# Final sum of squares of the "mixpost" norm split across the last projection group, and the filler matmuls moved to another PSUM bank

A Trainium2 kernel in raw Bass, reviewed for correctness before it was run.

## The reference

~~~python
import jax, jax.numpy as jnp
from jax import lax
import numpy as np
import math
D_MODEL = 2048
BATCH = 1
SEQ = 256
DEPTH = 2
CHUNK = 64
Q_BLOCK = 128
N_A = DEPTH // 2
N_B = DEPTH - N_A
PLE_DIM = 256
RMS_EPS = 1e-6
NEG_INF = -1e30
SB_HEAD_DIM = 128
SB_HEADS = D_MODEL // SB_HEAD_DIM
SB_WIDTH = SB_HEADS * SB_HEAD_DIM
QK_NOPE_DIM = 128
QK_ROPE_DIM = 64
V_HEAD_DIM = 128
MLA_HEADS = D_MODEL // V_HEAD_DIM
Q_LORA_RANK = D_MODEL // 4
KV_LORA_RANK = D_MODEL // 4
MLA_WIDTH = MLA_HEADS * V_HEAD_DIM
QK_HEAD_DIM = QK_NOPE_DIM + QK_ROPE_DIM
ROPE_THETA = 10000.0
def rms_norm(x, g):
    xf = x.astype(jnp.float32)
    y = xf * lax.rsqrt(jnp.mean(xf * xf, axis=-1, keepdims=True) + RMS_EPS)
    return (y * g.astype(jnp.float32)).astype(x.dtype)
def rope_tables(seq_len):
    inv = 1.0 / (ROPE_THETA ** (jnp.arange(0, QK_ROPE_DIM, 2, dtype=jnp.float32) / QK_ROPE_DIM))
    ang = jnp.arange(seq_len, dtype=jnp.float32)[:, None] * inv[None, :]
    return jnp.cos(ang), jnp.sin(ang)
def apply_rope(t, cos, sin):
    tf = t.astype(jnp.float32)
    t1, t2 = jnp.split(tf, 2, axis=-1)
    return jnp.concatenate([t1 * cos - t2 * sin, t1 * sin + t2 * cos], axis=-1).astype(t.dtype)
def to_blocks(t):
    b, s = t.shape[:2]
    t = t.reshape((b, s // Q_BLOCK, Q_BLOCK) + t.shape[2:])
    return jnp.moveaxis(t, 1, 0)
def from_blocks(t):
    t = jnp.moveaxis(t, 0, 1)
    return t.reshape((t.shape[0], t.shape[1] * t.shape[2]) + t.shape[3:])
def stick_breaking_attention(q, k, v):
    s_len, dh = q.shape[1], q.shape[-1]
    scale = dh ** -0.5
    kpos = jnp.arange(s_len)
    def one_block(args):
        i, qi = args
        qpos = i * Q_BLOCK + jnp.arange(Q_BLOCK)
        z = jnp.einsum('bqhd,bkhd->bhqk', qi, k, preferred_element_type=jnp.float32) * scale
        strict = kpos[None, :] < qpos[:, None]
        log_keep = jnp.where(strict, jax.nn.log_sigmoid(-z), 0.0)
        later = lax.cumsum(log_keep, axis=3, reverse=True) - log_keep
        w = jnp.where(strict, jnp.exp(jax.nn.log_sigmoid(z) + later), 0.0)
        return jnp.einsum('bhqk,bkhd->bqhd', w.astype(v.dtype), v)
    out = lax.map(one_block, (jnp.arange(s_len // Q_BLOCK), to_blocks(q)))
    return from_blocks(out)
def mla_attention(q_nope, q_rope, k_nope, k_rope, v):
    s_len = q_nope.shape[1]
    scale = QK_HEAD_DIM ** -0.5
    kchunk = jnp.arange(s_len) // CHUNK
    def one_block(args):
        i, qn, qr = args
        qchunk = (i * Q_BLOCK + jnp.arange(Q_BLOCK)) // CHUNK
        s = (jnp.einsum('bqhd,bkhd->bhqk', qn, k_nope, preferred_element_type=jnp.float32)
             + jnp.einsum('bqhr,bkr->bhqk', qr, k_rope, preferred_element_type=jnp.float32)) * scale
        s = jnp.where(kchunk[None, :] <= qchunk[:, None], s, NEG_INF)
        prob = jax.nn.softmax(s, axis=-1)
        return jnp.einsum('bhqk,bkhd->bqhd', prob.astype(v.dtype), v)
    out = lax.map(one_block, (jnp.arange(s_len // Q_BLOCK), to_blocks(q_nope), to_blocks(q_rope)))
    return from_blocks(out)
def mixer_a(h, w_in, w_out):
    b, s, _ = h.shape
    q, k, v, g = jnp.split(h @ w_in, 4, axis=-1)
    heads = lambda t: t.reshape(b, s, SB_HEADS, SB_HEAD_DIM)
    o = stick_breaking_attention(heads(q), heads(k), heads(v)).reshape(b, s, SB_WIDTH)
    return (o * jax.nn.silu(g)) @ w_out
def shared_kv(x, kv_norm, w_dkv, kv_latent_norm, w_uk, w_uv, cos, sin):
    b, s, _ = x.shape
    ckv, k_rope = jnp.split(rms_norm(x, kv_norm) @ w_dkv, [KV_LORA_RANK], axis=-1)
    ckv = rms_norm(ckv, kv_latent_norm)
    k_nope = (ckv @ w_uk).reshape(b, s, MLA_HEADS, QK_NOPE_DIM)
    v = (ckv @ w_uv).reshape(b, s, MLA_HEADS, V_HEAD_DIM)
    k_rope = apply_rope(k_rope, cos, sin)
    return k_nope, k_rope, v
def mixer_b(h, kv, w_in, q_latent_norm, w_uq, w_out, cos, sin):
    b, s, _ = h.shape
    k_nope, k_rope, v = kv
    cq, g = jnp.split(h @ w_in, [Q_LORA_RANK], axis=-1)
    q = (rms_norm(cq, q_latent_norm) @ w_uq).reshape(b, s, MLA_HEADS, QK_HEAD_DIM)
    q_nope, q_rope = jnp.split(q, [QK_NOPE_DIM], axis=-1)
    q_rope = apply_rope(q_rope, cos[:, None, :], sin[:, None, :])
    o = mla_attention(q_nope, q_rope, k_nope, k_rope, v).reshape(b, s, MLA_WIDTH)
    return (o * jax.nn.silu(g)) @ w_out
def residual_update(x, out, g_post, p_i, w_pp, w_pg):
    x = x + rms_norm(out, g_post)
    return x + (p_i @ w_pp) * jax.nn.sigmoid(x @ w_pg)
def first_inputs(seed: int = 0) -> dict:
    key = jax.random.key(seed)
    ks = jax.random.split(key, 17)
    def w(k, shape, fan_in):
        return jax.random.normal(k, shape, jnp.float32) * fan_in ** -0.5
    def gain(k, shape):
        return 1.0 + 0.05 * jax.random.normal(k, shape, jnp.float32)
    return {
        "x": jax.random.normal(ks[0], (BATCH, SEQ, D_MODEL), jnp.float32),
        "p": jax.random.normal(ks[1], (DEPTH, BATCH, SEQ, PLE_DIM), jnp.float32),
        "norm_pre": gain(ks[2], (DEPTH, D_MODEL)),
        "norm_post": gain(ks[3], (DEPTH, D_MODEL)),
        "w_in_a": w(ks[4], (N_A, D_MODEL, 4 * SB_WIDTH), D_MODEL),
        "w_out_a": w(ks[5], (N_A, SB_WIDTH, D_MODEL), SB_WIDTH),
        "w_in_b": w(ks[6], (N_B, D_MODEL, Q_LORA_RANK + MLA_WIDTH), D_MODEL),
        "q_latent_norm": gain(ks[7], (N_B, Q_LORA_RANK)),
        "w_uq": w(ks[8], (N_B, Q_LORA_RANK, MLA_HEADS * QK_HEAD_DIM), Q_LORA_RANK),
        "w_out_b": w(ks[9], (N_B, MLA_WIDTH, D_MODEL), MLA_WIDTH),
        "kv_norm": gain(ks[10], (D_MODEL,)),
        "w_dkv": w(ks[11], (D_MODEL, KV_LORA_RANK + QK_ROPE_DIM), D_MODEL),
        "kv_latent_norm": gain(ks[12], (KV_LORA_RANK,)),
        "w_uk": w(ks[13], (KV_LORA_RANK, MLA_HEADS * QK_NOPE_DIM), KV_LORA_RANK),
        "w_uv": w(ks[14], (KV_LORA_RANK, MLA_WIDTH), KV_LORA_RANK),
        "w_ple_proj": w(ks[15], (DEPTH, PLE_DIM, D_MODEL), PLE_DIM),
        "w_ple_gate": w(ks[16], (DEPTH, D_MODEL, D_MODEL), D_MODEL),
    }
def first_block(x, p, norm_pre, norm_post, w_in_a, w_out_a, w_in_b, q_latent_norm, w_uq, w_out_b,
              kv_norm, w_dkv, kv_latent_norm, w_uk, w_uv, w_ple_proj, w_ple_gate):
    cos, sin = rope_tables(x.shape[1])
    for i in range(N_A):
        out = mixer_a(rms_norm(x, norm_pre[i]), w_in_a[i], w_out_a[i])
        x = residual_update(x, out, norm_post[i], p[i], w_ple_proj[i], w_ple_gate[i])
    kv = shared_kv(x, kv_norm, w_dkv, kv_latent_norm, w_uk, w_uv, cos, sin)
    for j in range(N_B):
        i = N_A + j
        out = mixer_b(rms_norm(x, norm_pre[i]), kv, w_in_b[j], q_latent_norm[j], w_uq[j], w_out_b[j], cos, sin)
        x = residual_update(x, out, norm_post[i], p[i], w_ple_proj[i], w_ple_gate[i])
    return x
DEPTH_2 = 1
MIX_WIDTH = D_MODEL
ATTN_WIDTH = MIX_WIDTH // 2
CONV_WIDTH = MIX_WIDTH - ATTN_WIDTH
N_HEADS = 8
HEAD_DIM = ATTN_WIDTH // N_HEADS
QK_DIM = HEAD_DIM // 2
CONV_K = 3
D_FF = ((8 * D_MODEL + 3 * 256 - 1) // (3 * 256)) * 256
N_BUCKETS = 32
MAX_DISTANCE = 128
NORM_EPS = 1e-6
SUBLN_EPS = 1e-5
IN_COLS = 3 * ATTN_WIDTH + 3 * CONV_WIDTH
def rms_norm_2(x, g, eps=NORM_EPS):
    xf = x.astype(jnp.float32)
    y = xf * lax.rsqrt(jnp.mean(xf * xf, axis=-1, keepdims=True) + eps)
    return (y * g.astype(jnp.float32)).astype(x.dtype)
def rel_bucket(dist):
    n = jnp.maximum(dist, 0)
    max_exact = N_BUCKETS // 2
    nf = jnp.maximum(n, max_exact).astype(jnp.float32)
    large = max_exact + (jnp.log(nf / max_exact) / math.log(MAX_DISTANCE / max_exact)
                         * (N_BUCKETS - max_exact)).astype(jnp.int32)
    large = jnp.minimum(large, N_BUCKETS - 1)
    return jnp.where(n < max_exact, n, large)
def diff_attention(q, k, v, lam, rel_bias):
    b, s = q.shape[0], q.shape[1]
    nb = s // Q_BLOCK
    scale = QK_DIM ** -0.5
    k_pos = jnp.arange(s, dtype=jnp.int32)
    q_blocks = q.reshape(b, nb, Q_BLOCK, N_HEADS, 2, QK_DIM).transpose(1, 0, 2, 3, 4, 5)
    starts = jnp.arange(nb, dtype=jnp.int32) * Q_BLOCK
    def block(args):
        q_blk, start = args
        q_pos = start + jnp.arange(Q_BLOCK, dtype=jnp.int32)
        dist = q_pos[:, None] - k_pos[None, :]
        bias = jnp.transpose(rel_bias[rel_bucket(dist)], (2, 0, 1)).astype(jnp.float32)
        logits = jnp.einsum('bqhcd,bkhcd->bhcqk', q_blk, k).astype(jnp.float32) * scale
        logits = logits + bias[None, :, None]
        logits = jnp.where(dist >= 0, logits, -jnp.inf)
        p = jax.nn.softmax(logits, axis=-1)
        w = (p[:, :, 0] - lam * p[:, :, 1]).astype(v.dtype)
        return jnp.einsum('bhqk,bkhe->bqhe', w, v)
    o = lax.map(block, (q_blocks, starts))
    return o.transpose(1, 0, 2, 3, 4).reshape(b, s, N_HEADS, HEAD_DIM)
def short_conv(h, w):
    return lax.conv_general_dilated(
        h, w[:, None, :].astype(h.dtype), window_strides=(1,),
        padding=[(CONV_K - 1, 0)], dimension_numbers=('NWC', 'WIO', 'NWC'),
        feature_group_count=h.shape[-1])
def second_inputs(seed: int = 0) -> dict:
    key = jax.random.key(seed)
    ks = jax.random.split(key, 20)
    f32 = jnp.float32
    nrm = lambda k, shape, s: jax.random.normal(k, shape, f32) * s
    gain = lambda k, shape: 1.0 + 0.05 * jax.random.normal(k, shape, f32)
    return {
        "x": jax.random.normal(ks[0], (BATCH, SEQ, D_MODEL), f32),
        "w_in": nrm(ks[1], (DEPTH_2, D_MODEL, IN_COLS), D_MODEL ** -0.5),
        "w_out": nrm(ks[2], (DEPTH_2, MIX_WIDTH, D_MODEL), MIX_WIDTH ** -0.5),
        "lambda_q1": nrm(ks[3], (DEPTH_2, QK_DIM), 0.1),
        "lambda_k1": nrm(ks[4], (DEPTH_2, QK_DIM), 0.1),
        "lambda_q2": nrm(ks[5], (DEPTH_2, QK_DIM), 0.1),
        "lambda_k2": nrm(ks[6], (DEPTH_2, QK_DIM), 0.1),
        "subln_gain": gain(ks[7], (DEPTH_2, HEAD_DIM)),
        "conv_w": nrm(ks[8], (DEPTH_2, CONV_K, CONV_WIDTH), CONV_K ** -0.5),
        "conv_norm_gain": gain(ks[9], (DEPTH_2, CONV_WIDTH)),
        "rel_bias": nrm(ks[10], (N_BUCKETS, N_HEADS), 0.5),
        "w_gate": nrm(ks[11], (DEPTH_2, D_MODEL, D_FF), D_MODEL ** -0.5),
        "w_up": nrm(ks[12], (DEPTH_2, D_MODEL, D_FF), D_MODEL ** -0.5),
        "w_down": nrm(ks[13], (DEPTH_2, D_FF, D_MODEL), D_FF ** -0.5),
        "norm_mix_pre": gain(ks[14], (DEPTH_2, D_MODEL)),
        "norm_mix_post": gain(ks[15], (DEPTH_2, D_MODEL)),
        "norm_ffn_pre": gain(ks[16], (DEPTH_2, D_MODEL)),
        "norm_ffn_post": gain(ks[17], (DEPTH_2, D_MODEL)),
    }
def second_block(x, w_in, w_out, lambda_q1, lambda_k1, lambda_q2, lambda_k2, subln_gain,
              conv_w, conv_norm_gain, rel_bias, w_gate, w_up, w_down,
              norm_mix_pre, norm_mix_post, norm_ffn_pre, norm_ffn_post):
    b, s, _ = x.shape
    A, C = ATTN_WIDTH, CONV_WIDTH
    split_at = [A, 2 * A, 3 * A, 3 * A + C, 3 * A + 2 * C]
    for l in range(DEPTH_2):
        lambda_init = 0.8 - 0.6 * math.exp(-0.3 * l)
        hn = rms_norm_2(x, norm_mix_pre[l])
        proj = hn @ w_in[l]
        q, k, v, gate_b, gate_c, hc = jnp.split(proj, split_at, axis=-1)
        q = q.reshape(b, s, N_HEADS, 2, QK_DIM)
        k = k.reshape(b, s, N_HEADS, 2, QK_DIM)
        v = v.reshape(b, s, N_HEADS, HEAD_DIM)
        lam = (jnp.exp(jnp.sum(lambda_q1[l].astype(jnp.float32) * lambda_k1[l].astype(jnp.float32)))
               - jnp.exp(jnp.sum(lambda_q2[l].astype(jnp.float32) * lambda_k2[l].astype(jnp.float32)))
               + lambda_init)
        a = diff_attention(q, k, v, lam, rel_bias)
        a = rms_norm_2(a, subln_gain[l], SUBLN_EPS) * (1.0 - lambda_init)
        a = a.reshape(b, s, A)
        c = gate_b * short_conv(gate_c * hc, conv_w[l])
        c = rms_norm_2(c, conv_norm_gain[l])
        mix = jnp.concatenate([a, c], axis=-1) @ w_out[l]
        x = x + rms_norm_2(mix, norm_mix_post[l])
        hn = rms_norm_2(x, norm_ffn_pre[l])
        f = (jax.nn.silu(hn @ w_gate[l]) * (hn @ w_up[l])) @ w_down[l]
        x = x + rms_norm_2(f, norm_ffn_post[l])
    return x
def setup_inputs(seed=0):
    out = dict(first_inputs(seed))
    for name, value in second_inputs(seed + 1).items():
        if name != "x":
            out[name + "_2"] = value
    return out
def reference(
    x, p, norm_pre, norm_post, w_in_a, w_out_a, w_in_b, q_latent_norm, w_uq, w_out_b, kv_norm,
    w_dkv, kv_latent_norm, w_uk, w_uv, w_ple_proj, w_ple_gate, w_in_2, w_out_2, lambda_q1_2,
    lambda_k1_2, lambda_q2_2, lambda_k2_2, subln_gain_2, conv_w_2, conv_norm_gain_2, rel_bias_2,
    w_gate_2, w_up_2, w_down_2, norm_mix_pre_2, norm_mix_post_2, norm_ffn_pre_2,
    norm_ffn_post_2,
):
    x = first_block(
        x, p, norm_pre, norm_post, w_in_a, w_out_a, w_in_b, q_latent_norm, w_uq, w_out_b,
        kv_norm, w_dkv, kv_latent_norm, w_uk, w_uv, w_ple_proj, w_ple_gate,
    )
    return second_block(
        x, w_in_2, w_out_2, lambda_q1_2, lambda_k1_2, lambda_q2_2, lambda_k2_2, subln_gain_2,
        conv_w_2, conv_norm_gain_2, rel_bias_2, w_gate_2, w_up_2, w_down_2, norm_mix_pre_2,
        norm_mix_post_2, norm_ffn_pre_2, norm_ffn_post_2,
    )
_drawn_inputs = setup_inputs
def setup_inputs(seed=0):
    import zlib
    import numpy as np
    out = dict(_drawn_inputs(seed))
    spreads = {}
    factors = {'lambda_q2_2': 8.0,
     'lambda_k2_2': 8.0,
     'subln_gain_2': 31.068,
     'conv_norm_gain_2': 22.538,
     'norm_ffn_post_2': 2.675,
     'lambda_q1_2': 64.0,
     'lambda_k1_2': 8.0}
    for name, (base, spread) in spreads.items():
        noise = np.random.default_rng([zlib.crc32(name.encode()), seed]).standard_normal(out[name].shape)
        drawn = base * np.exp(spread * noise) if base else spread * noise
        out[name] = __import__('jax').numpy.asarray(drawn.astype(out[name].dtype))
    for name, factor in factors.items():
        out[name] = (out[name] * factor).astype(out[name].dtype)
    return out
~~~

## The kernel before

This version failed with a data race:

~~~text
PsumBankConflict: PSUM bank conflict (core 0): Activation READ(ps) and the earlier PE WRITE(ps) both use PSUM bank 6, partitions 0-31, and nothing orders them: the earlier instruction is PE instruction #7878 and engine Activation is only synchronized with PE instructions through #7868. Two engines may not access one 2048-byte PSUM bank within the same 32-partition quadrant at the same time, reads included and whether or not their bytes overlap (here partitions 0-127 on PE and 0-127 on Activation): the bank is one single-ported RAM per partition and the hardware does not arbitrate. On trn2 the NEFF runs to completion and NRT reports TRAINIUM_NC_ERROR_TYPE_PSUM_COLLISION (NRT_EXEC_COMPLETED_WITH_ERR, code 1004), a colliding read can return corrupted data and a colliding Activation or DVE write is mostly dropped; measured for every pairing of a PE write, an Activation read or write and a DVE read or write in one block, clean across quadrants and across banks. Order the two with a semaphore wait, or put them on different banks. (neuron-cc's scheduler fences such pairs, in a pass concourse does not run; Tile serializes the accesses to each PSUM bank.)
Prior Instruction I-8828 :  PE Matmult out=[dt.float32@ps_set+3328:[[4096, 128], [1, 128]]] in=[dt.float32@CS_92_set+768:[[1408, 128], [1, 128]], dt.float32@CS_92_set+384:[[1408, 128], [1, 128]]] start_tensor_calc=True stop_tensor_calc=True tile_size=(128, 128) tile_position=(0, 0) 
[cut]
~~~

Parts that the change does not touch are left out, as marked.

~~~python
import itertools
import math
from collections import deque
from contextlib import ExitStack
from dataclasses import dataclass, field
import numpy as np
import concourse.bass as bass
from concourse import mybir
F32 = mybir.dt.float32
F32R = mybir.dt.float32r
BF16 = mybir.dt.bfloat16
ALU = mybir.AluOpType
ACT = mybir.ActivationFunctionType
AX = mybir.AxisListType
P = 128
S = 256
D = 2048
KD = D // P
ROWS = [("pre0", 16), ("pre1", 16), ("mixpre", 16), ("post0", 16), ("post1", 16), ("kv", 16), ("mixpost", 16),
        ("ffnpre", 16), ("ffnpost", 16), ("ckv", 4), ("cq", 4), ("cw0", 8), ("cw1", 8), ("cw2", 8), ("cn", 8),
        ("sub", 1)]
GCOL = {n: sum(r for _, r in ROWS[:i]) for i, (n, r) in enumerate(ROWS)}
NROW2 = sum(r for _, r in ROWS) - P
NRAW = 3
NSPL = 4
AHEAD = 4
CH = 1024
CONST = ["ident", "flip", "tri", "ones", "perm", "mask", "cos", "sin", "negones"]
CW = {"cos": 256, "sin": 256}
NCST = sum(CW.get(n, P) for n in CONST)
OUTB = ((0, 4), (4, 4), (8, 4), (12, 2), (14, 2))
OUTB2 = ((0, 4), (4, 2), (6, 4), (10, 4), (14, 2))
RESB = ((0, 1), (1, 1)) + tuple((c, 2) for c in range(2, KD, 2))
YPARTS = ((0, 0, 1024), (0, 1024, 2048), (1, 0, 1024), (1, 1024, 1536), (1, 1536, 2048))
APART = (("mixpost", 7),)
XPARTS = ((0, 2), (2, 4), (4, 8), (8, 12), (12, 16))
QBLOCKS = ((0, P), (P, 384))
class Signals:
    def __init__(self):
        self.count, self.when, self.final = {}, {}, False
    def begin(self, final):
        self.count, self.final = {}, final
    def ev(self, sem, *names, by=1):
# ... lines 44 to 101 left out
class Plan:
# ... lines 103 to 139 left out
    def splits(self, upto):
# ... lines 141 to 143 left out
        while self.split_lo <= min(upto - 1, self.total - 1):
            self.put("split_lo", self.split_lo)
            self.split_lo += 1
    def begin(self, g, banks=None):
        nb = 2 if g.natural else (g.nt + 1) // 2 * (1 if g.one else 2)
        g.banks = banks or self.take(nb)
# ... lines 150 to 152 left out
        self.groups[g.name] = g
    def feed(self, g):
        ci = g.fed
        ks = g.kts[ci:ci + (1 if ci < g.ones else g.per)]
# ... lines 157 to 173 left out
        self.turn(self.bg)
    def rest(self, g):
        while g.fed < len(g.kts):
            self.feed(g)
# ... lines 178 to 187 left out
def build(nc, a, cst, onehot, gains, lams, out):
    ctx = ExitStack()
    with ctx:
        BASE = 16512
# ... lines 192 to 200 left out
        H = sb("H", [P, KD, 2 * S], F32R)
        R1 = pos[0]
        O = at_("O", [P, KD, 2 * S], F32R, R1)
        SL = [R1 + 32768 + 18432 * s for s in range(2)]
# ... lines 205 to 209 left out
        T = at_("T", [P, KD, S], F32, SL[0])
        PP = at_("PP", [P, KD, S], F32, SL[1])
        RAWL = {"ckv": at_("RAWL0", [P, 4, S], F32, SL[1]), "cq": at_("RAWL1", [P, 4, S], F32, SL[0])}
        GC = at_("GC", [P, 4, S], F32, SL[0] + 12288)
        CT = [at_(f"CT{m}", [P, 4, S], F32, SL[1 - m] + 12288 * (1 - m)) for m in range(2)]
        XNAT = at_("XNAT", [P, 2, D], F32, BASE + 16384)
        GROW = at_("GROW", [P, D], F32, BASE + 32768)
        ACTS = at_("ACTS", [P, 24, 2 * S], F32R, R1)
        T2 = at_("T2", [P, 2, D], F32, R1 + 49152)
        SG = at_("SG", [P, 4, S], F32, R1 + 65536)
        XN = at_("XN", [P, 2, D], F32, SL[0])
        GN = at_("GN", [P, 2, P], F32, SL[1])
        OH = at_("OH", [32, 384], F32, SL[1] + 1024)
        RB = at_("RB", [32, 8], F32, SL[1] + 2560)
        MR = at_("MR", [1, 384], F32, SL[1] + 2592)
        BV = at_("BV", [8, 384], F32, SL[1] + 4128)
        LM = at_("LM", [1, 4, 64], F32, SL[1] + 5664)
        LP = at_("LP", [1, 2, 64], F32, SL[1] + 6688)
        LS = at_("LS", [1, 8], F32, SL[1] + 7200)
        NG = at_("NG", [P, 2, P], F32, SL[1] + 7232)
        pos[0] = R1 + 69632
        L1 = pos[0]
        CKV = sb("CKV", [P, 4, 2 * S], F32R)
        CQ = sb("CQ", [P, 4, 2 * S], F32R)
        RT = at_("RT", [P, 8, S], F32, L1)
        KR = sb("KR", [P, S])
        PN = sb("PN", [P, 2, S])
        RAW = sb("RAW", [P, NRAW, CH])
        WH = sb("WH", [P, NSPL, CH], F32R)
        WL = sb("WL", [P, NSPL, CH], F32R)
        CS = sb("CS", [P, NCST])
# ... lines 241 to 246 left out
        GAIN = sb("GAIN", [P, 256])
        NLAM = sb("NLAM", [P, 3])
        EPS = sb("EPS", [P, 1])
        TMP = [sb(f"TMP{i}", [P, 2, S]) for i in range(2)]
        SQ = sb("SQ", [P, 2, S])
        ACC = sb("ACC", [P, 2, S])
        RSX = sb("RSX", [P, S])
        RS = sb("RS", [P, S])
        RC = sb("RC", [P, 2])
        F1 = sb("F1", [P, 2, 384])
        F2 = sb("F2", [P, 2, 384])
        RV, RW = SQ[:, 0, :], SQ[:, 1, :]
        SM = sb("SM", [P, 16])
        TMPG = [sb(f"TMPG{i}", [P, 2, S]) for i in range(2)]
        if pos[0] > 229344:
            raise ValueError(f"SBUF over by {pos[0] - 229344}")
        ps = ctx.enter_context(nc.psum_tensor("ps", [P, 8, 512], F32))
        bvd = nc.dram_tensor("bvd", (8, 384), F32, kind="Internal").ap()
        def sem(name):
            return ctx.enter_context(nc.semaphore(name))
# ... lines 267 to 300 left out
        LASTSQ = {"pre0": 7, "post0": 7, "kv": 7, "ckv": 1, "cq": 1, "post1": 7, "mixpre": 7, "conv": 3,
                  "mixpost": 7, "ffnpre": 7}
        NDIM = {"ckv": 512, "cq": 512, "conv": 1024}
        def ordered(total):
# ... lines 305 to 307 left out
            def task(*units):
                return deque(u if isinstance(u, tuple) else (None, u) for u in units)
            def do(kind, *args, makes=(), frees=(), bank=()):
                def unit():
                    pl.put(kind, *args, *[pl.bank.get(b) for b in bank], makes=makes)
# ... lines 313 to 320 left out
            def xfetch(c):
                return do("xfetch", c, makes=[("xcopy", c)], bank=[4 + c // 2 % 2],
                          frees=[(4 + c // 2 % 2, ("xcopy", c))])
            def xgain(c):
# ... lines 325 to 329 left out
            def rstd(norm, cols=False, b=6):
                units = [do("ones", norm, b, bank=[b], frees=[(b, ("rs", norm))]), do("rstd", norm, b,
                                                                                      makes=[("rs", norm)])]
                return units
            def rcols(norm):
                return do("rcols", norm, bank=[7], frees=[(7, ("rc", norm))], makes=[("rc", norm)])
            pl.put("idle", 2, "first")
            do("gain0", bank=[7], frees=[(7, ("gain0",))])()
            pl.put("idle", 3, "first")
            xfetch(0)()
            pl.put("idle", 2, "first")
            xfetch(2)()
            pl.put("idle", 4, "first")
            xgain(0)()
            pl.splits(1)
# ... lines 345 to 351 left out
            setup = [(("sqx",), None), None, both(*rstd("pre0")), None, None, None, rcols("pre0"),
                     do("gain1", bank=[7], frees=[(7, ("gain1",))]), do("consts"),
                     do("biasrow", bank=[6], frees=[(6, ("biasrow",))], makes=[("bv",)]),
                     do("lam_dot"), None,
                     do("lam_all", bank=[7], frees=[(7, ("lam",))], makes=[("lam",)]),
                     do("ptiles", 0, bank=[7], frees=[(7, ("ptr", 0))], makes=[("p", 0)])]
            pl.bg.append(task(*setup))
            def att_a(p):
                h0 = 2 * p
                return task(
                    do("a_scores", p, bank=[6, 7]), do("a_exp", p), None, do("a_soft", p), None, None,
                    do("a_cum", p), None, None,
                    do("a_pv", p, makes=[("pv", "A", p)]),
# ... lines 365 to 369 left out
                g = Group(name, w, c0, 4, K16, H, h, dst=dst, war=war, **kw)
                pl.dense(g)
                pl.evict(g)
            for j in range(4):
                s = j % 2
                if j >= 2:
                    pl.need(("o0", 4 * (j - 2) + 3))
                war = (("pv", "A", 2 * j - 3),) if j >= 2 else ()
                if j == 1:
                    pl.need(("p", 0))
                    war = (("lam",), ("in", "bv"), ("gain1",), ("consts",))
                norm = "pre0" if j else ""
                head(f"q{j}", 512 * j, qT[s], war, scale=P ** -0.5, norm=norm, late=not j,
                     ones=0 if j else 2)
                head(f"k{j}", D + 512 * j, kT[s], war, norm=norm, late=not j)
                pl.need(("rc", "pre0"))
                head(f"v{j}", 2 * D + 512 * j, Vn[s], war, natural=True, norm="pre0")
                if j == 0:
                    pl.put("late_scale", "q0", "pre0", False)
                    pl.put("late_scale", "k0", "pre0", False)
                pl.bg.append(att_a(2 * j))
                pl.bg.append(att_a(2 * j + 1))
                head(f"g{j}", 3 * D + 512 * j, gT[s], war, norm="pre0", silu=True)
                pl.made.add(("g", "A", j))
            pl.h_read = pl.last_chunk()
            def outproj(name, src, kts, xs, x, dst, norm):
                gs = [Group(f"{name}{n_}", src, P * t0, nt, kts, xs, x, per=8 // nt, dst=dst[:, t0:t0 + nt, :],
                            lead=n_ == 1, solo=(norm, t0 // 2) in APART) for n_, (t0, nt) in enumerate(blocks_of(norm))]
                for n_, (t0, nt) in enumerate(blocks_of(norm)):
                    g = gs[n_]
                    if norm != "mixpost" or n_ > 1:
                        pl.dense(g)
                    elif n_ == 0:
                        pl.begin(g)
                        pl.begin(gs[1])
                        for _ in range(2):
                            pl.feed(g)
                            pl.feed(g)
                            pl.feed(gs[1])
                    if norm == "mixpost" and n_ < 2:
                        pl.rest(g)
                    pl.evict(g)
                    for i in range(t0 // 2, (t0 + nt) // 2):
                        pl.put("square", norm, i)
                        if i and (norm, i) not in APART:
                            pl.put("addsq", norm, i)
                        if (norm, i) not in APART:
                            pl.put("tgain", norm, i)
            def residual(norm, war, made):
                units = []
                for n_, (c, n) in enumerate(RESB):
                    u = [do("res", norm, c, n, war)]
                    if n_:
                        c0, n0 = RESB[n_ - 1]
                        u.append(do("res_low", norm, c0, n0, makes=[(*made, c0 + q) for q in range(n0)]))
                    units.append(both(*u))
                units.append(do("res_low", norm, KD - 2, 2, makes=[(*made, KD - 2), (*made, KD - 1)]))
                return units
            def tail(l, w_out, xs, x, wpp, wpg, nextnorm):
                norm = f"post{l}"
                outproj(f"out{l}_", w_out, K16, xs, x, T, norm)
                pl.o_read = pl.last_chunk()
                pl.drain(pl.bg)
                def pp(m, banks=None):
                    g = Group(f"pp{l}_{m}", wpp, 512 * m, 4, [0, 1], CQ, ("ptile", l), dst=PP[:, 4 * m:4 * m + 4, :],
                              war=(("pv", "AB"[l], 7),), one=True)
                    pl.dense(g, banks)
                    return g
# ... lines 438 to 453 left out
                def gated(m):
# ... lines 455 to 458 left out
                    pl.fg.append(task(do("gupd", l, m), do("next", l, m, 0, war, makes=made[0]),
                                      do("next", l, m, 1, war, makes=[*made[1], ("next", l, m, 1)])))
                pl.begin(gates[0], early)
                pl.begin(gates[1], late)
                for _ in range(8):
                    pl.feed(gates[0])
                    pl.feed(gates[1])
                gated(0)
                gated(1)
# ... lines 468 to 519 left out
            for j in range(4):
# ... lines 521 to 524 left out
                K4 = [0, 1, 2, 3]
                def groupb(name, src, xs, x, dst, kts=K4, **kw):
                    g = Group(f"{name}b{j}", src, kw.pop("c0", 512 * j), kw.pop("nt", 4), kts, xs, x, dst=dst, **kw)
                    pl.dense(g)
# ... lines 529 to 623 left out
            for n_ in range(4):
                pl.feed(g0)
                pl.feed(g0)
                if n_ == 3:
                    pl.evict(g0)
                pl.feed(u0[0])
            pl.evict(u0[0])
            pl.dense(u0[1])
            pl.evict(u0[1])
            pl.need(("rs", "ffnpre"))
            pl.put("late_scale", "fg0", "ffnpre", True)
            for g in u0:
                pl.put("late_scale", g.name, "ffnpre", False)
            up(0, 0)
            prev = ("up", 0)
            for part, (f0, f1) in enumerate(((0, 6), (6, 11))):
                for f in range(max(f0, 1), f1):
                    g = Group(f"fg{f}", wg, 512 * f, 4, K16, H, ("h3",), dst=SG, norm="ffnpre", silu=True,
                              war=(("up", f - 1),), lead=f in (1, 6))
                    pl.dense(g)
                    pl.need(("up", f - 1, 1))
                    pl.evict(g)
                    g = Group(f"fu{f}", wu, 512 * f, 4, K16, H, ("h3",), tmp=True, norm="ffnpre",
                              war=(("up", f - 1),))
                    pl.dense(g)
                    pl.evict(g)
                    up(f, f0)
                if part == 0:
                    for m in range(4):
                        g = Group(f"dn0_{m}", wdn, 512 * m, 4, list(range(24)), ACTS, ("a", 0), natural=True,
                                  dst=T2[:, :, 512 * m:512 * m + 512])
                        pl.dense(g)
# ... lines 656 to 659 left out
            for m in range(4):
                units += [None, do("rows", m, bank=[6, 7]), None,
                          do("rows_out", m, frees=[(b, ("rowed", m)) for b in (6, 7)])]
            pl.bg.append(task(*units))
            for m in range(4):
                g = Group(f"dn1_{m}", wdn, 512 * m, 4, list(range(24, 44)), ACTS, ("a24",), natural=True, k0=24)
                pl.dense(g)
                pl.put("down", m)
                for b in g.banks:
                    pl.bank[b] = ("free", g.name, 0)
            pl.drain(pl.bg)
            pl.put("last_norm")
            pl.put("finish")
            return pl
        n_chunks = len(ordered(0).chunks)
        plan = ordered(n_chunks)
        steps, groups, chunks = plan.steps, plan.groups, plan.chunks
        INRSX = ("pre0", "kv", "mixpre", "ffnpre")
        XHIGH = {"post0": O, "post1": O, "mixpost": H}
        def normed(norm):
            return RSX if norm in INRSX else RS
        def sq_source(norm, i):
            if norm == "pre0":
                return tiles(xT, 2 * i), ("xcopy", 2 * i)
            if norm in ("post0", "post1", "mixpost"):
                out_ = {"post0": "out0_", "post1": "out1_", "mixpost": "out2_"}[norm]
                n_, t0 = next((n_, t0) for n_, (t0, nt) in enumerate(blocks_of(norm)) if t0 <= 2 * i < t0 + nt)
                return tiles(T, 2 * i), ("sum", f"{out_}{n_}", i - t0 // 2)
            if norm == "kv":
                return tiles(xT, 2 * i), ("xnew", 0, 2 * i)
            if norm == "mixpre":
                return tiles(xT, 2 * i), ("xnew", 1, 2 * i)
            if norm in ("ckv", "cq"):
                return tiles(RAWL[norm], 2 * i), ("ready", norm, i)
            if norm == "conv":
                return tiles(CT[i // 2], 2 * (i % 2)), ("cmix", i // 2, i % 2)
            return tiles(xT, 2 * i), ("xres", "mixpost", max(2 * i, 1))
        def slot_of(kind, p):
            return (p // 2) % 2, 2 * (p % 2)
        def rope_tiles(which):
            return [KR[:, :]] if which == "kr" else [qR[which % 2][:, i, :] for i in range(2)]
        def tensor_engine(e):
            pe = Waits(e)
            def mm(o, l, r, start=False):
                return e.matmul(o, l, r, start=start, stop=True, skip_group_check=True)
            def idle(n, when):
                l, r = (TMPG[1][:, 0, 0:P], TMPG[1][:, 1, 0:P]) if when == "first" else (C["ones"], C["cos"][:, 0:P])
                for _ in range(n):
                    mm(ps[:, 6, S:384], l, r, True)
            def tr(o, i):
                idn = C["ident"] if i.shape[0] == P else C["ident"][0:i.shape[0], 0:i.shape[0]]
                return e.transpose(o, i, idn)
            def chunk(i, name, ci, ks, part):
                g = groups[name]
                n = len(ks) * g.nt * P
                hi = WH[:, i % NSPL, 0:n].rearrange("p (c n) -> p c n", c=len(ks))
                lo = WL[:, i % NSPL, 0:n].rearrange("p (c n) -> p c n", c=len(ks))
                first, last = ci == 0, i == g.chunks[-1]
                pe.wait_ge(at("lo", i))
                if g.natural:
                    b = g.banks[0]
                    if first and part == 0:
                        for q in g.banks:
                            if g.bank_war[q]:
                                pe.wait_ge(at(*g.bank_war[q]))
                    for j, k in list(enumerate(ks))[part * len(ks) // 2:(part + 1) * len(ks) // 2]:
                        pe.wait_ge(at(*g.x, k))
                        kx = k - g.k0
                        for t in range(2):
                            xh = g.xs[:, kx, t * P:(t + 1) * P]
                            xl = g.xs[:, kx, S + t * P:S + (t + 1) * P]
                            mm(ps[:, b + t, :], xh, hi[:, j, :], first and j == 0)
                            mm(ps[:, b + t, :], xh, lo[:, j, :])
                            m = mm(ps[:, b + t, :], xl, hi[:, j, :])
                    if part:
                        m.then_inc(*ev(dense_done, ("used", i), *([("full", name, 0)] if last else [])))
                    return
                js, ts_ = range(len(ks)), range(g.nt)
                slow = not last and (g.slow or not first)
                order = list(itertools.product(js, ts_)) if slow else [(j, t) for t in ts_ for j in js]
                for j, t in order[part * len(order) // 2:(part + 1) * len(order) // 2]:
                    b, k = g.banks[t // 2 if g.one else t], ks[j]
                    if first and j == 0 and g.bank_war[b]:
                        pe.wait_ge(at(*g.bank_war[b]))
                    pe.wait_ge(at(*g.x, k))
                    if first and g.lead and j == 0 and t == 0:
                        mm(ps[:, b, 0:S], C["ones"], C["cos"], True)
                    wh, wl = hi[:, j, t * P:(t + 1) * P], lo[:, j, t * P:(t + 1) * P]
                    if g.solo:
                        o = ps[:, b, 0:S]
                        mm(o, wh, g.xs[:, k, 0:S], first and j == 0)
                        mm(o, wh, g.xs[:, k, S:2 * S])
                        m = mm(o, wl, g.xs[:, k, 0:S])
                    elif g.one:
                        o = ps[:, b, t % 2 * S:(t % 2 + 1) * S]
                        mm(o, wh, g.xs[:, k, 0:S], first and j == 0 and t % 2 == 0)
                        mm(o, wh, g.xs[:, k, S:2 * S])
                        m = mm(o, wl, g.xs[:, k, 0:S])
                    else:
                        mm(ps[:, b, :], wh, g.xs[:, k, :], first and j == 0)
                        m = mm(ps[:, b, S:2 * S], wl, g.xs[:, k, 0:S])
                    end = j == js[-1] and t == g.nt - 1
                    whole = last and j == js[-1] and (g.solo or t % 2 == 1 or end)
                    names = ([("full", name, t if g.solo else t // 2)] if whole else []) + ([("used", i)] if end else [])
                    if names:
                        m.then_inc(*ev(dense_done, *names))
            def pv(kind, slot, vi, nb, p):
                for j in range(nb):
                    vc = (vi + j) * P
                    mm(ps[:, 6 + j, P:S], Vn[slot][:, 1, vc:vc + P], F1[:, j, S:384], True)
                    m = mm(ps[:, 6 + j, 0:S], Vn[slot][:, 0, vc:vc + P], F1[:, j, 0:S])
                m.then_inc(*ev(attended, ("pv", kind, p)))
            def turn(j):
                tr(ps[:, 6 + j, 0:P], F2[:, j, 0:P])
                tr(ps[:, 6 + j, P:S], F2[:, j, P:S])
                return tr(ps[:, 6 + j, S:384], F2[:, j, S:384])
            for kind, *args in steps:
                if kind == "chunk":
                    chunk(*args)
                elif kind == "idle":
                    n, when = args
                    if when == "first":
                        pe.wait_ge(at("zeros",))
                    idle(n, when)
                elif kind == "gain0":
                    pe.wait_ge(at("in", "ident"), at("in", "gain0"))
                    tr(ps[:, 7, 0:P], GN[:, 0, :]).then_inc(*ev(turned, ("tgain0",)))
                elif kind == "xfetch":
                    c, war = args
                    b = 4 + c // 2 % 2
                    part = next(m for m, (c0, c1) in enumerate(XPARTS) if c0 <= c < c1)
                    pe.wait_ge(at("in", f"x{part}"), at(*war) if war else None)
                    for j in range(2):
                        for t in range(2):
                            m = tr(ps[:, b, j * S + t * P:j * S + (t + 1) * P], XN[:, t, (c + j) * P:(c + j + 1) * P])
                    m.then_inc(*ev(turned, ("xt", c)))
                elif kind == "ones":
                    norm, b, war = args
                    i = LASTSQ[norm]
                    apart = (norm, i) in APART
                    pe.wait_ge(at(*war) if war else None, at("in", "cst"), at("acc", norm, i - apart))
                    if not apart:
                        pe.wait_ge(at("folded", norm))
                        mm(ps[:, b, 0:S], C["ones"], ACC[:, 0, :], True).then_inc(*ev(summed_sq, ("ones", norm)))
                    else:
                        mm(ps[:, b, 0:S], C["ones"], ACC[:, 0, :], True)
                        mm(ps[:, b, 0:S], C["ones"], ACC[:, 1, :])
                        pe.wait_ge(at("sqhalf", norm))
                        mm(ps[:, b, 0:S], C["ones"], SQ[:, 0, :])
                        idle(2, norm)
                        pe.wait_ge(at("sq", norm, i))
                        mm(ps[:, b, 0:S], C["ones"], SQ[:, 1, :]).then_inc(*ev(summed_sq, ("ones", norm)))
                        idle(16, norm)
                elif kind == "rcols":
                    norm, war = args
                    pe.wait_ge(at(*war) if war else None, at("rs", norm))
                    rs = normed(norm)
                    tr(ps[:, 7, 0:P], rs[:, 0:P])
                    tr(ps[:, 7, P:S], rs[:, P:S]).then_inc(*ev(turned, ("trc", norm)))
                elif kind == "gain1":
                    pe.wait_ge(at(*args[0]), at("in", "gain1"))
                    tr(ps[:, 7, 0:NROW2], GN[0:NROW2, 1, :]).then_inc(*ev(turned, ("tgain1",)))
                elif kind == "biasrow":
                    pe.wait_ge(at(*args[0]), at("in", "oh"), at("in", "rb"), at("in", "mr"))
                    mm(ps[0:8, 6, 0:384], RB[:, :], OH[:, :], True)
                    mm(ps[0:8, 6, 0:384], C["ones"][0:1, 0:8], MR[:, :]).then_inc(*ev(turned, ("tbias",)))
                elif kind == "lam_all":
                    pe.wait_ge(at(*args[0]), at("lamv",))
                    mm(ps[:, 7, 0:3], C["ones"][0:1, :], LS[:, 4:7], True).then_inc(*ev(turned, ("tlam",)))
                elif kind == "ptiles":
                    l, war = args[0], args[-1]
                    pe.wait_ge(at(*war), at("in", f"p{l}"))
                    for k in range(2):
                        for t in range(2):
                            m = tr(ps[:, 7, k * S + t * P:k * S + (t + 1) * P], PN[:, t, k * P:(k + 1) * P])
                    m.then_inc(*ev(turned, ("tp", l)))
                elif kind == "a_scores":
                    p, w6, w7 = args
                    s, i0 = slot_of("A", p)
                    pe.wait_ge(at(*w6), at(*w7), at("ready", f"q{p // 2}", p % 2), at("ready", f"k{p // 2}", p % 2))
                    for j in range(2):
                        q, k = qT[s][:, i0 + j, :], kT[s][:, i0 + j, :]
                        mm(ps[:, 6 + j, S:384], k[:, P:S], q[:, P:S], True)
                        m = mm(ps[:, 6 + j, 0:S], k[:, 0:P], q)
                    m.then_inc(*ev(attended, ("scores", "A", p)))
                elif kind == "a_cum":
                    p, = args
                    pe.wait_ge(at("masked", p), at("consts",))
                    for j in range(2):
                        b = 6 + j
# ... lines 850 to 854 left out
                elif kind == "a_pv":
                    p, = args
                    s, i0 = slot_of("A", p)
                    pe.wait_ge(at("weights", "A", p), at("ready", f"v{p // 2}", 0))
                    pv("A", s, i0, 2, p)
                elif kind == "b_scores":
                    p, w6, w7 = args
                    s, i0 = slot_of("B", p)
                    jg = p // 2
                    pe.wait_ge(at(*w6), at(*w7), at("ready", f"kb{jg}", p % 2), at("ready", f"qb{jg}", p % 2),
                               at("roped", "kr"), at("roped", jg))
                    for j in range(2):
# ... lines 867 to 869 left out
                        qr, kr = qR[s][r0:r0 + 64, i // 2, :], KR[r0:r0 + 64, :]
                        mm(ps[:, b, 0:P], identb[:, :], negb[1][:, :], True)
                        mm(ps[:, b, S:384], identb[:, :], negb[1][:, :])
                        mm(ps[:, b, 0:P], qr[:, 0:P], kr[:, 0:P])
# ... lines 874 to 877 left out
                elif kind == "b_turn":
                    p, = args
                    pe.wait_ge(at("probs", "B", p))
                    turn(0)
                    turn(1).then_inc(*ev(attended, ("turned", "B", p)))
                elif kind == "b_pv":
                    p, = args
                    s, i0 = slot_of("B", p)
                    pe.wait_ge(at("weights", "B", p), at("ready", f"vb{p // 2}", 0))
                    pv("B", s, i0, 2, p)
                elif kind == "c_scores":
                    hd, w6, w7 = args
                    s, i = hd // 4, hd % 4
                    pe.wait_ge(at(*w6), at(*w7), at("ready", f"qc{s}", i // 2), at("ready", f"kc{s}", i // 2))
                    for j in range(2):
                        b, r0 = 6 + j, 64 * j
# ... lines 894 to 897 left out
                elif kind == "c_turn":
                    hd, = args
                    pe.wait_ge(at("probs", "C", hd))
                    turn(0).then_inc(*ev(attended, ("turned", "C", hd)))
                elif kind == "c_pv":
                    hd, = args
                    pe.wait_ge(at("weights", "C", hd), at("ready", f"vc{hd // 4}", 0))
                    pv("C", hd // 4, hd % 4, 1, hd)
                elif kind == "c_ones":
                    hd, = args
                    pe.wait_ge(at("csq", hd))
                    mm(ps[:, 7, 0:S], C["ones"], F2[:, 0, 0:S], True).then_inc(*ev(attended, ("cones", hd)))
                elif kind == "rope_perm":
                    which, war = args
                    pe.wait_ge(at(*war), at("krs",) if which == "kr" else at("ready", f"rb{which}", 0))
                    for n_, x in enumerate(rope_tiles(which)):
                        m = mm(ps[:, 7, n_ * S:(n_ + 1) * S], C["perm"], x, n_ == 0)
                    m.then_inc(*ev(turned, ("perm", which)))
                elif kind == "rows":
                    m_, w6, w7 = args
                    pe.wait_ge(at(*w6), at(*w7), at("xres", "mixpost", KD - 2))
                    for t in range(2):
                        for j in range(4):
                            m = tr(ps[:, 6 + t, j * P:(j + 1) * P], xT[:, 4 * m_ + j, t * P:(t + 1) * P])
                    m.then_inc(*ev(turned, ("trow", m_)))
        def scalar_engine(e):
# ... lines 924 to 943 left out
            for kind, *args in steps:
# ... lines 945 to 1008 left out
                elif kind == "rstd":
                    norm, b = args
                    rs = normed(norm)
                    exp_table()
                    ac.wait_ge(at("ones", norm), at("eps",))
                    act(RW, ps[:, b, 0:S], ACT.Ln, scale=1.0 / NDIM.get(norm, D), bias=EPS[:, :]).then_inc(
                        *ev(squared, ("ln", norm)))
# ... lines 1016 to 1044 left out
                elif kind == "gated":
                    which, p = args[0], args[1]
                    OB = {"A": O, "B": H}[which]
# ... lines 1048 to 1145 left out
                elif kind == "conv":
# ... lines 1147 to 1149 left out
                    ac.wait_ge(at(*ready), at(*(sq_free[0] if i else acc_free[0])))
                    act((SQ if i else ACC)[:, :, :], src, ACT.Square).then_inc(
                        *ev(squared, ("sq", "conv", i), *([("acc", "conv", 0)] if not i else [])))
                    if i:
# ... lines 1154 to 1179 left out
        def vector_engine(e):
# ... lines 1181 to 1200 left out
            def sum_squares(norm, i):
                tt(ACC[:, :, :], ACC[:, :, :], SQ[:, :, :], ALU.add).then_inc(*ev(added, ("acc", norm, i)))
                if i == LASTSQ[norm] and (norm, i) not in APART:
                    dv.wait_ge(now(added))
                    tt(ACC[:, 0, :], ACC[:, 0, :], ACC[:, 1, :], ALU.add).then_inc(*ev(added, ("folded", norm)))
            def softmax_max(b0, n, scale, p, kind):
                dv.wait_ge(now(dve_att))
# ... lines 1208 to 1217 left out
            for kind, *args in steps:
# ... lines 1219 to 1268 left out
                elif kind == "addsq":
                    norm, i = args
                    dv.wait_ge(at("sq", norm, i), at("acc", norm, i - 1))
                    sum_squares(norm, i)
                elif kind == "rstd":
# ... lines 1274 to 1344 left out
                elif kind == "gated_low":
                    which, p = args
                    OB = {"A": O, "B": H}[which]
# ... lines 1348 to 1437 left out
                elif kind == "next":
# ... lines 1439 to 1444 left out
                    if i:
                        dv.wait_ge(at("sq", name, i), at("acc", name, i - 1))
                        sum_squares(name, i)
                elif kind == "hb":
# ... lines 1449 to 1468 left out
                elif kind == "rope":
                    which, = args
                    xs = rope_tiles(which)
                    tm = TMP[1]
                    dv.wait_ge(at("perm", which), at("in", "cst"), now(x_low))
                    for n_, x in enumerate(xs):
                        m = tt(tm[:, n_, :], ps[:, 7, n_ * S:(n_ + 1) * S], C["sin"], ALU.mult)
# ... lines 1476 to 1502 left out
                elif kind == "conv":
# ... lines 1504 to 1508 left out
                    if i:
                        dv.wait_ge(at("sq", "conv", i), at("acc", "conv", i - 1))
                        sum_squares("conv", i)
                elif kind == "cnorm":
# ... lines 1513 to 1569 left out
        def sync_engine(e):
            sp = Waits(e)
            xr = a["x"].rearrange("a (t p) d -> p (a t) d", p=P)
            def load_chunk(i):
# ... lines 1574 to 1576 left out
                for off, n, src in chunks[i][0]:
# ... lines 1578 to 1581 left out
                    e.dma_start(dst, src).then_inc(*ev(raw_in[slot], ("raw", i), by=16))
            e.dma_start(CS[:, 0:P], cst[:, 0:P]).then_inc(*ev(landed["ident"], ("in", "ident"), by=16))
            def load_x(m):
                c0, c1 = XPARTS[m]
# ... lines 1586 to 1605 left out
        def gpsimd_engine(e):
            gp = Waits(e)
            gp.wait_ge(at("in", "x4"))
            e.dma_start(CS[:, P:NCST], cst[:, P:NCST]).then_inc(*ev(landed["cst"], ("in", "cst"), by=16))
            e.dma_start(NG[:, :, :], cst[:, NCST:NCST + 2 * P].rearrange("p (a b) -> p a b", a=2)).then_inc(
                *ev(landed["neg"], ("in", "neg"), by=16))
            e.dma_start(PN[:, :, :], a["p"][0, 0].rearrange("(t p) d -> p t d", p=P)).then_inc(
# ... lines 1613 to 1650 left out
_INS = ["x", "p", "w_in_a", "w_out_a", "w_in_b", "w_uq", "w_out_b", "w_dkv", "w_uk", "w_uv", "w_ple_proj",
# ... lines 1652 to 1682 left out
def kernel(**inputs):
# ... lines 1684 to 1687 left out
    for name in _INS:
        v = np.ascontiguousarray(inputs[name])
        arrays[f"in_{name}"] = v
        aps[name] = nc.dram_tensor(f"in_{name}", v.shape, mybir.dt.from_np(v.dtype), kind="ExternalInput").ap()
    cst, oh = constants()
    arrays["cst"], arrays["oh"] = cst, oh
    c_ap = nc.dram_tensor("cst", cst.shape, F32, kind="ExternalInput").ap()
    o_ap = nc.dram_tensor("oh", oh.shape, F32, kind="ExternalInput").ap()
# ... lines 1696 to 1701 left out
    g_ap = nc.dram_tensor("gains", arrays["gains"].shape, F32, kind="ExternalInput").ap()
    l_ap = nc.dram_tensor("lams", arrays["lams"].shape, F32, kind="ExternalInput").ap()
    y = nc.dram_tensor("out", (1, S, D), F32, kind="ExternalOutput").ap()
# ... lines 1705 to 1708 left out
~~~

## The change

The change removes the bank 6 collision between the filler matmuls and the ScalarE `Ln` that reads the norm sum. The filler matmuls in `idle` now write bank 7, so bank 6 holds only the sum. For the "mixpost" norm, the two ones-matmuls over `ACC` become a new step, `ones_acc`. It is issued before the last chunk of the solo projection group, so only the two `SQ` matmuls remain on the critical path. The trailing filler is shortened from 16 to 12 matmuls.

~~~diff
--- before.py
+++ after.py
@@ -396,9 +396,15 @@
                 gs = [Group(f"{name}{n_}", src, P * t0, nt, kts, xs, x, per=8 // nt, dst=dst[:, t0:t0 + nt, :],
                             lead=n_ == 1, solo=(norm, t0 // 2) in APART) for n_, (t0, nt) in enumerate(blocks_of(norm))]
                 for n_, (t0, nt) in enumerate(blocks_of(norm)):
                     g = gs[n_]
-                    if norm != "mixpost" or n_ > 1:
+                    if g.solo:
+                        pl.begin(g)
+                        while g.fed < len(g.kts) - g.per:
+                            pl.feed(g)
+                        do("ones_acc", norm, 6, bank=[6])()
+                        pl.rest(g)
+                    elif norm != "mixpost" or n_ > 1:
                         pl.dense(g)
                     elif n_ == 0:
                         pl.begin(g)
                         pl.begin(gs[1])
@@ -704,9 +710,9 @@
                 return e.matmul(o, l, r, start=start, stop=True, skip_group_check=True)
             def idle(n, when):
                 l, r = (TMPG[1][:, 0, 0:P], TMPG[1][:, 1, 0:P]) if when == "first" else (C["ones"], C["cos"][:, 0:P])
                 for _ in range(n):
-                    mm(ps[:, 6, S:384], l, r, True)
+                    mm(ps[:, 7, S:384], l, r, True)
             def tr(o, i):
                 idn = C["ident"] if i.shape[0] == P else C["ident"][0:i.shape[0], 0:i.shape[0]]
                 return e.transpose(o, i, idn)
             def chunk(i, name, ci, ks, part):
@@ -775,8 +781,13 @@
                 return tr(ps[:, 6 + j, S:384], F2[:, j, S:384])
             for kind, *args in steps:
                 if kind == "chunk":
                     chunk(*args)
+                elif kind == "ones_acc":
+                    norm, b, war = args
+                    pe.wait_ge(at(*war) if war else None, at("in", "cst"), at("acc", norm, LASTSQ[norm] - 1))
+                    mm(ps[:, b, 0:S], C["ones"], ACC[:, 0, :], True)
+                    mm(ps[:, b, 0:S], C["ones"], ACC[:, 1, :])
                 elif kind == "idle":
                     n, when = args
                     if when == "first":
                         pe.wait_ge(at("zeros",))
@@ -796,21 +807,18 @@
                 elif kind == "ones":
                     norm, b, war = args
                     i = LASTSQ[norm]
                     apart = (norm, i) in APART
-                    pe.wait_ge(at(*war) if war else None, at("in", "cst"), at("acc", norm, i - apart))
                     if not apart:
+                        pe.wait_ge(at(*war) if war else None, at("in", "cst"), at("acc", norm, i))
                         pe.wait_ge(at("folded", norm))
                         mm(ps[:, b, 0:S], C["ones"], ACC[:, 0, :], True).then_inc(*ev(summed_sq, ("ones", norm)))
                     else:
-                        mm(ps[:, b, 0:S], C["ones"], ACC[:, 0, :], True)
-                        mm(ps[:, b, 0:S], C["ones"], ACC[:, 1, :])
                         pe.wait_ge(at("sqhalf", norm))
                         mm(ps[:, b, 0:S], C["ones"], SQ[:, 0, :])
-                        idle(2, norm)
                         pe.wait_ge(at("sq", norm, i))
                         mm(ps[:, b, 0:S], C["ones"], SQ[:, 1, :]).then_inc(*ev(summed_sq, ("ones", norm)))
-                        idle(16, norm)
+                        idle(12, norm)
                 elif kind == "rcols":
                     norm, war = args
                     pe.wait_ge(at(*war) if war else None, at("rs", norm))
                     rs = normed(norm)
~~~

## The check

The check is the build for the chip, then a run in the instruction-level simulator with its race detector on. The run must end, and the outputs must be finite and agree with the reference within bounds. The ways it can end:

A. it passes
B. a data race: two accesses to the same memory (SBUF, PSUM or DRAM) that nothing orders, a PSUM bank conflict among them
C. a semaphore race: a wait that different increments can meet, or an increment or clear that is not ordered with a wait and can change what the wait sees
D. deadlock or hang: instructions wait on each other for ever, whether the build finds the cycle, the simulator stops, or the run times out
E. NaN or inf turns up in an output or on the way
F. wrong values: finite, but they differ from the reference by more than the check allows
G. a read of memory that was never written or still holds another tile's data, or an access out of bounds
H. the build refuses the kernel: no space, an operand or instruction that the hardware rules do not allow, or a check of the builder such as low-precision accumulation
I. the chip stops the program with an error

## The review, before the run

**Bank 6 at the mixpost norm (the old fault).** The `Ln` reads `ps[:, b, 0:S]` with b = 6 after `at("ones", norm)`. PE's last write to bank 6 before that is the `SQ[:, 1, :]` matmul, which carries the increment. The filler behind it now writes `ps[:, 7, S:384]`, so this pair is separated.

**`ones_acc` accumulation.** The step opens bank 6 with `start=True` on `ACC[:, 0, :]` and adds `ACC[:, 1, :]`. Later `ones` adds both `SQ` halves without start. The `idle(2, norm)` that sat between them in the same bank is gone. Nothing shown claims bank 6 between the two steps. The bank's earlier reader is covered by `pe.wait_ge(at(*war) if war else None, ...)` in `ones_acc`, so dropping that wait from the apart branch of `ones` is sound.

**Feeding.** For the solo group nt = 2, so `per=8 // nt` is 4 and `kts` has 16 entries. If every feed takes 4, the loop runs at `fed` = 0, 4 and 8 and stops at 12; `pl.rest(g)` feeds the last four. All 16 are fed once.

**Deadlock.** `ones_acc` waits for `("acc", "mixpost", 6)`. `addsq` for i = 6 is put after the eviction of the tile 10 to 13 block, before the solo group begins. It does not depend on the solo group, so no cycle appears.

**Numerics.** The sum is ACC half 0 + ACC half 1 + SQ half 0 + SQ half 1.

**Filler at mixpost on bank 7.** Bank 7's last attention readers come well before this point. The next shown user, `rows`, is PE itself and writes after the filler in program order. The allocator's bank range is not shown, so some doubt remains.

**Filler at start-up on bank 7 (least trusted).** `idle` is shared, and its other callers are at the head of the plan:

- `pl.put("idle", 2, "first")`
- `do("gain0", bank=[7], frees=[(7, ("gain0",))])()`
- `pl.put("idle", 3, "first")`
- `xfetch(0)()`, `pl.put("idle", 2, "first")`, `xfetch(2)()`, `pl.put("idle", 4, "first")`

On PE, `gain0` does `tr(ps[:, 7, 0:P], GN[:, 0, :]).then_inc(*ev(turned, ("tgain0",)))`. GpSimd and DMA cannot reach PSUM, so ScalarE or VectorE must copy the gains out of bank 7. The `frees` entry names that event, `("gain0",)`.

The next PE instructions are three `mm(ps[:, 7, S:384], l, r, True)`. Their only wait is `at("zeros",)`, already satisfied by the first `idle` two steps earlier. `idle` is put with `pl.put` and no bank argument, so it never receives the `("gain0",)` wait.

The reader is therefore synchronized with PE only through the `gain0` transpose. The three filler writes behind it have no order against the read, whichever comes first in simulated time. The later two and four fillers add no such wait either: the `xfetch` steps use banks 4 and 5 and wait on x DMAs and their own war.

Columns 0–127 and 256–383 do not overlap, but that does not help. The Trainium skill's PSUM page states that two engines touching one bank in the same 32-partition quadrant collide regardless of byte address, reads included. Both accesses span all 128 partitions.

Before the change these fillers wrote bank 6 while `gain0` used bank 7, so the start-up was clean. The conflict now comes at the very start of the run, ahead of any wrong value.

**Other.** No SBUF allocation or shape changes, and no semaphore increment is added or removed.

Chances: A 4%, B 91%, C 1%, D 1%, E 0.5%, F 1%, G 0.5%, H 0.5%, I 0.5%.

Forecast: B.

## The result

The version failed with a data race.

~~~text
PsumBankConflict: PSUM bank conflict (core 0): DVE READ(ps) and the earlier PE WRITE(ps) both use PSUM bank 7, partitions 0-31, and nothing orders them: the earlier instruction is PE instruction #6 and engine DVE is only synchronized with PE instructions through #3. Two engines may not access one 2048-byte PSUM bank within the same 32-partition quadrant at the same time, reads included and whether or not their bytes overlap (here partitions 0-127 on PE and 0-127 on DVE): the bank is one single-ported RAM per partition and the hardware does not arbitrate. On trn2 the NEFF runs to completion and NRT reports TRAINIUM_NC_ERROR_TYPE_PSUM_COLLISION (NRT_EXEC_COMPLETED_WITH_ERR, code 1004), a colliding read can return corrupted data and a colliding Activation or DVE write is mostly dropped; measured for every pairing of a PE write, an Activation read or write and a DVE read or write in one block, clean across quadrants and across banks. Order the two with a semaphore wait, or put them on different banks. (neuron-cc's scheduler fences such pairs, in a pass concourse does not run; Tile serializes the accesses to each PSUM bank.)
Prior Instruction I-122 :  PE Matmult out=[dt.float32@ps_set+3840:[[4096, 128], [1, 128]]] in=[dt.float32@TMPG1_110_set+256:[[512, 128], [1, 128]], dt.float32@TMPG1_110_set:[[512, 128], [1, 128]]] start_tensor_calc=True stop_tensor_calc=True tile_size=(128, 128) tile_position=(0, 0) 
Current Instruction I-13095 : DVE TensorCopy wait:S[turned]>=1 out=[dt.float32@GAIN_96_set:[[256, 128], [1, 128]]] in=[dt.float32@ps_set+3584:[[4096, 128], [1, 128]]]  update:S[small]++1
~~~

## The repair

A later version passed the same check. Against the failing version:

~~~diff
--- before.py
+++ after.py
@@ -705,19 +705,19 @@
         def rope_tiles(which):
             return [KR[:, :]] if which == "kr" else [qR[which % 2][:, i, :] for i in range(2)]
         def tensor_engine(e):
             pe = Waits(e)
             def mm(o, l, r, start=False):
                 return e.matmul(o, l, r, start=start, stop=True, skip_group_check=True)
             def idle(n, when):
                 l, r = (TMPG[1][:, 0, 0:P], TMPG[1][:, 1, 0:P]) if when == "first" else (C["ones"], C["cos"][:, 0:P])
                 for _ in range(n):
-                    mm(ps[:, 7, S:384], l, r, True)
+                    mm(ps[:, 6 if when == "first" else 7, S:384], l, r, True)
             def tr(o, i):
                 idn = C["ident"] if i.shape[0] == P else C["ident"][0:i.shape[0], 0:i.shape[0]]
                 return e.transpose(o, i, idn)
             def chunk(i, name, ci, ks, part):
                 g = groups[name]
                 n = len(ks) * g.nt * P
                 hi = WH[:, i % NSPL, 0:n].rearrange("p (c n) -> p c n", c=len(ks))
                 lo = WL[:, i % NSPL, 0:n].rearrange("p (c n) -> p c n", c=len(ks))
                 first, last = ci == 0, i == g.chunks[-1]
@@ -811,19 +811,19 @@
                     if not apart:
                         pe.wait_ge(at(*war) if war else None, at("in", "cst"), at("acc", norm, i))
                         pe.wait_ge(at("folded", norm))
                         mm(ps[:, b, 0:S], C["ones"], ACC[:, 0, :], True).then_inc(*ev(summed_sq, ("ones", norm)))
                     else:
                         pe.wait_ge(at("sqhalf", norm))
                         mm(ps[:, b, 0:S], C["ones"], SQ[:, 0, :])
                         pe.wait_ge(at("sq", norm, i))
                         mm(ps[:, b, 0:S], C["ones"], SQ[:, 1, :]).then_inc(*ev(summed_sq, ("ones", norm)))
-                        idle(12, norm)
+                        idle(18, norm)
                 elif kind == "rcols":
                     norm, war = args
                     pe.wait_ge(at(*war) if war else None, at("rs", norm))
                     rs = normed(norm)
                     tr(ps[:, 7, 0:P], rs[:, 0:P])
                     tr(ps[:, 7, P:S], rs[:, P:S]).then_inc(*ev(turned, ("trc", norm)))
                 elif kind == "gain1":
                     pe.wait_ge(at(*args[0]), at("in", "gain1"))
                     tr(ps[:, 7, 0:NROW2], GN[0:NROW2, 1, :]).then_inc(*ev(turned, ("tgain1",)))
~~~

## Which parts matter

Each of these was run through the same check:

- only the part of the repair at lines 714 to 714 (from `mm(ps[:, 7, S:384], l, r, True)`) of the failing version: passed the check
- only the part of the repair at lines 820 to 820 (from `idle(12, norm)`) of the failing version: failed with a data race, as before

## Why

**The fault.** The change moved every filler matmul by rewriting one line inside the shared helper `idle`:

`mm(ps[:, 7, S:384], l, r, True)`

The mixpost fillers needed to leave bank 6, because the `Ln` in `rstd` reads that bank. But `idle` also serves the start of the plan, and there bank 7 is already in use:

- `pl.put("idle", 2, "first")`
- `do("gain0", bank=[7], frees=[(7, ("gain0",))])()`
- `pl.put("idle", 3, "first")`

**How the message comes about.** Counting the PE matmuls from one, the first `idle` gives #1 and #2. The `gain0` transpose into `ps[:, 7, 0:P]` is #3. The next `idle` gives #4, #5 and #6.

The transpose carries `.then_inc(*ev(turned, ("tgain0",)))`. The DVE copy into `GAIN` waits for `S[turned]>=1`, so it is ordered behind PE only through #3, as the tool says. PE has no wait on that copy before #4 to #6. Their only wait is `at("zeros",)`, which the first `idle` step had already passed. The tool names #6; by the same count #4 and #5 are unordered too.

The addresses agree. Bank 7 starts at element 7 × 512 = 3584, which is where the DVE reads. The filler writes at 3584 + 256 = 3840, which is column `S` of bank 7. Its operands are the first 128 columns of each half of `TMPG1`, which only the `when == "first"` branch selects, so this is a start-up filler and not a mixpost one. The columns are disjoint, but both accesses cover partitions 0–127 of one bank.

The plan's bank bookkeeping could not help. `do("gain0", bank=[7], ...)` records who frees bank 7, but `pl.put("idle", ...)` claims no bank, so the step never receives the `("gain0",)` event to wait on.

**The repair.** The line that matters is `mm(ps[:, 6 if when == "first" else 7, S:384], l, r, True)`. Run alone, it passed the check.

At start-up the fillers return to bank 6. The first other use of that bank in the lines printed is the pre0 `ones` matmul. It follows the fillers on PE, and its reader waits for its increment. At mixpost the fillers stay on bank 7, away from the `Ln`. The conflicting pair therefore uses two different banks in both places. That is a cure by separation, not a change that merely hides the pair from the checker.

The other line, `idle(12, norm)` to `idle(18, norm)`, has nothing to do with the fault. Run alone it failed with a data race as before, and the first line passed with 12 left in place.

**Not settled.** The evidence does not show what the longer filler gains in time. It does not show how far the two accesses would overlap on a chip. Making the fillers behind `gain0` wait for `("gain0",)` while staying on bank 7 should also order them against that read, but that was not run; the first `idle` step, which comes before the transpose on PE, could not take that wait without a deadlock.

## On a chip

Yes, it could do harm: the Trainium skill's PSUM page reports that a TensorE write overlapping a VectorE read of one bank and quadrant raises `PSUM_COLLISION`, ends the run with status 1004, and mostly gives the reader wrong data, even at disjoint columns. Here the reader fills `GAIN`, so norm gains could be corrupted. Whether the accesses meet on a given run depends on timing that nothing shown measures.

## The review in hindsight

The review was right, in both the letter and the place. The deciding step was to follow the edited helper to its other callers: "`idle` is shared, and its other callers are at the head of the plan". It then found that the second `idle` step, straight after `gain0`, has no wait on the bank's reader: "`idle` is put with `pl.put` and no bank argument, so it never receives the `("gain0",)` wait."

It also closed the tempting excuse that columns 0–127 and 256–383 do not overlap. It left open whether ScalarE or VectorE reads bank 7; the run shows DVE, and the printed lines of the build function did not include that copy.

Its remaining doubt about the mixpost fillers on bank 7 is answered by the passing run of the one-line repair, which leaves them there. No real flaw stands out.

## What to carry to other kernels

When a change moves a shared helper's scratch writes to another PSUM bank, list every caller of the helper and, for each, who last read the new bank and what makes the writer wait for that read. Filler matmuls are real writes: if they bypass the bank bookkeeping, they inherit none of its waits. A semaphore increment on one matmul orders its reader only against matmuls up to that one, and disjoint columns give no protection inside one bank and quadrant.
